# A change to a kernel

A Trainium2 kernel in Tile. Each change is traced through the code before it is run; then its result is given, and at the end why.

## The inputs

From the reference program:

~~~python
D_MODEL = 1024
BATCH = 1
SEQ = 256
DEPTH = 1
HEAD_DIM = 64
MOBA_HEADS = 8
MOBA_WIDTH = MOBA_HEADS * HEAD_DIM
MOBA_BLOCK = 256
MOBA_TOPK = 3
MOBA_Q_CHUNK = 16
DIFF_HEADS = 4
DIFF_QK_DIM = HEAD_DIM
DIFF_V_DIM = 2 * HEAD_DIM
DIFF_WIDTH = DIFF_HEADS * DIFF_V_DIM
MIX_WIDTH = MOBA_WIDTH + DIFF_WIDTH
IN_SPLITS = (MOBA_WIDTH, MOBA_WIDTH, MOBA_WIDTH,
             DIFF_HEADS * 2 * DIFF_QK_DIM, DIFF_HEADS * 2 * DIFF_QK_DIM, DIFF_WIDTH)
IN_COLS = sum(IN_SPLITS)
ATTN_Q_BLOCK = 128
ROPE_THETA = 10000.0
EPS = 1e-6
NEG_INF = -1e30
PEER_HEADS = 8
PEER_NKEYS = 128
PEER_EXPERTS = PEER_NKEYS * PEER_NKEYS
PEER_DK = 256
PEER_HALF = PEER_DK // 2
PEER_TOPK = 16
PEER_TOK_CHUNK = 128
kernel_name = "hymba_moba_diffattn_peer_layer"
_drawn_inputs = setup_inputs
def setup_inputs(seed: int = 0) -> dict:
    key = jax.random.key(seed)
    ks = jax.random.split(key, 20)
    f32 = jnp.float32
    def nrm(k, shape, scale):
        return jax.random.normal(k, shape, f32) * scale
    def gain(k, shape):
        return 1.0 + 0.01 * jax.random.normal(k, shape, f32)
    L = DEPTH
    return {
        "x": jax.random.normal(ks[0], (BATCH, SEQ, D_MODEL), f32),
        "attn_norm": gain(ks[1], (L, D_MODEL)),
        "w_in": nrm(ks[2], (L, D_MODEL, IN_COLS), D_MODEL ** -0.5),
        "q_norm_moba": gain(ks[3], (L, HEAD_DIM)),
        "k_norm_moba": gain(ks[4], (L, HEAD_DIM)),
        "q_norm_diff": gain(ks[5], (L, 2, DIFF_QK_DIM)),
        "k_norm_diff": gain(ks[6], (L, 2, DIFF_QK_DIM)),
        "lambda_q1": nrm(ks[7], (L, DIFF_QK_DIM), 0.1),
        "lambda_k1": nrm(ks[8], (L, DIFF_QK_DIM), 0.1),
        "lambda_q2": nrm(ks[9], (L, DIFF_QK_DIM), 0.1),
        "lambda_k2": nrm(ks[10], (L, DIFF_QK_DIM), 0.1),
        "moba_out_gain": gain(ks[11], (L, MOBA_HEADS, HEAD_DIM)),
        "diff_out_gain": gain(ks[12], (L, DIFF_HEADS, DIFF_V_DIM)),
        "w_out": nrm(ks[13], (L, MIX_WIDTH, D_MODEL), MIX_WIDTH ** -0.5),
        "ffn_norm": gain(ks[14], (L, D_MODEL)),
        "peer_query": nrm(ks[15], (L, D_MODEL, PEER_HEADS * PEER_DK), D_MODEL ** -0.5),
        "peer_sub_keys": nrm(ks[16], (L, PEER_HEADS, 2, PEER_NKEYS, PEER_HALF), PEER_HALF ** -0.5),
        "peer_down": nrm(ks[17], (L, PEER_EXPERTS, D_MODEL), D_MODEL ** -0.5),
        "peer_up": nrm(ks[18], (L, PEER_EXPERTS, D_MODEL), (PEER_HEADS * PEER_TOPK) ** -0.5),
    }
def setup_inputs(seed=0):
    import zlib
    import numpy as np
    out = dict(_drawn_inputs(seed))
    spreads = {}
    factors = {'attn_norm': 4.422,
     'q_norm_moba': 8.0,
     'k_norm_moba': 8.0,
     'q_norm_diff': 8.0,
     'k_norm_diff': 8.0,
     'lambda_k1': 29.152,
     'lambda_q2': 26.11,
     'lambda_k2': 38.515,
     'moba_out_gain': 50.525,
     'diff_out_gain': 64.0,
     'ffn_norm': 64.0,
     'lambda_q1': 8.0}
    for name, (base, spread) in spreads.items():
        noise = np.random.default_rng([zlib.crc32(name.encode()), seed]).standard_normal(out[name].shape)
        drawn = base * np.exp(spread * noise) if base else spread * noise
        out[name] = __import__('jax').numpy.asarray(drawn.astype(out[name].dtype))
    for name, factor in factors.items():
        out[name] = (out[name] * factor).astype(out[name].dtype)
    return out
~~~

## The kernel

This version passes the check below.

~~~python
import math
from contextlib import ExitStack
import numpy as np
import concourse.bass as bass
import concourse.tile as tile
from concourse import mybir
from concourse._compat import with_exitstack
FT = mybir.dt.float32
BF = mybir.dt.bfloat16
I32 = mybir.dt.int32
U32 = mybir.dt.uint32
AF = mybir.ActivationFunctionType
OP = mybir.AluOpType
AX = mybir.AxisListType
PSUM = bass.MemoryType.PSUM
P = 128
T = 256
NT = 2
D = 1024
KC = D // P
HD = 64
EPS = 1e-6
NKEY = 128
TOPK = 16
PH = 8
NSEL = PH * TOPK
NEG = -1e30
LAM0 = 0.8 - 0.6 * math.exp(-0.3 * 0)
PAIRS = [(a, b) for a in range(TOPK) for b in range(TOPK) if (a + 1) * (b + 1) <= TOPK]
NCAND = len(PAIRS)
RUNS = ((0, 1, 0, 8), (1, 1, 0, 4), (2, 1, 0, 2), (3, 1, 0, 2), (4, 4, 0, 1),
        (0, 1, 8, 8), (1, 1, 4, 4), (2, 1, 2, 3), (3, 1, 2, 2), (4, 1, 1, 2), (5, 3, 1, 1), (8, 8, 0, 1))
NHALF = 20
SEGS = ((0, 1, 16), (1, 1, 8), (2, 1, 5), (3, 1, 4), (4, 1, 3), (5, 1, 2), (6, 1, 2), (7, 1, 2), (8, 8, 1))
GT = 96
ST = T - GT
RING = 2
RING2 = 2
TRING = 7
JA = 36
WRING = 7
H_R, S_R = (3, 4, 6, 6, 6, 6, 5), 2
N_ACT = 2
OH = 2
@with_exitstack
def hymba_peer_kernel(ctx, tc, xT_d, x_d, an_d, fn_d, fnT_d, win_d, qkg_d, lam_d, og_d, wout_d,
                      wq_d, sk_d, uv_d, dn_d, rope_d, iop_d, outa_d, outb_d):
    nc = tc.nc
    V, S, G, PE = nc.vector, nc.scalar, nc.gpsimd, nc.tensor
    ctx.enter_context(tc.manual_schedule())
    left, right = ExitStack(), ExitStack()
    const = ctx.enter_context(tc.tile_pool(name="const", bufs=1))
    small = ctx.enter_context(tc.tile_pool(name="small", bufs=3))
    psA = ctx.enter_context(tc.tile_pool(name="psA", bufs=5, space=PSUM))
    psP = ExitStack()
    psB = psP.enter_context(tc.tile_pool(name="psB", bufs=3, space=PSUM))
    wts = left.enter_context(tc.tile_pool(name="wts", bufs=WRING))
    gat = ctx.enter_context(tc.tile_pool(name="gat", bufs=RING, side="right"))
    att = right.enter_context(tc.tile_pool(name="att", bufs=1, side="right"))
    aw = right.enter_context(tc.tile_pool(name="aw", bufs=2, side="right"))
    pj = ExitStack()
    pa = pj.enter_context(tc.tile_pool(name="pa", bufs=1, side="right"))
    pw = pj.enter_context(tc.tile_pool(name="pw", bufs=2, side="right"))
    def bcast(dst, src, n):
        nc.sync.dma_start(dst, bass.AP(tensor=src.tensor, offset=src.offset, ap=[[0, P], [1, n]]))
    def load_w(src, between=None):
        hs = []
        for hf in range(2):
            w = wts.tile([P, KC // 2, 512], FT, name="w")
            nc.sync.dma_start(w, src[:, hf * 4:hf * 4 + 4])
            hs.append(w)
            if between and hf == 0:
                between()
        return lambda k: hs[k // 4][:, k % 4]
    def ps():
        return psA.tile([P, 512], FT, name="psA")
    xT = [pa.tile([P, KC, P], FT, name=f"xT{t}") for t in range(NT)]
    x2 = [(att if t else const).tile([P, D], FT, name=f"x{t}") for t in range(NT)]
    an = pa.tile([P, KC], FT, name="an")
    nc.sync.dma_start(xT[0][:, :4], xT_d[0][:, :4])
    nc.scalar.dma_start(an, an_d)
    fnT = const.tile([P, KC], FT, name="fnT")
    rope = pa.tile([P, NT, 2, HD], FT, name="rope")
    qkg = pa.tile([P, 2, 6, HD], FT, name="qkg")
    lamt = pa.tile([P, 4, HD], FT, name="lamt")
    og = att.tile([P, D], FT, name="og")
    fn = att.tile([P, D], FT, name="fn")
    ij = pa.tile([P, P], I32, name="ij")
    G.iota(ij, pattern=[[1, P]], base=0, channel_multiplier=-1)
    ident = const.tile([P, P], FT, name="ident")
    V.tensor_scalar(ident, ij, 0.0, None, op0=OP.is_equal)
    identb = att.tile([P, P], BF, name="identb")
    V.tensor_scalar(identb, ij, 0.0, None, op0=OP.is_equal)
    maskb = att.tile([P, P], BF, name="maskb")
    V.tensor_scalar(maskb, ij, 0.0, NEG, op0=OP.is_gt, op1=OP.mult)
    iota = const.tile([P, NKEY], FT, name="iota")
    G.iota(iota, pattern=[[1, NKEY]], base=0, channel_multiplier=0, allow_small_or_imprecise_dtypes=True)
    def rsqrt(dst, ssq, n, mean):
        v = small.tile([P, n], FT, name="rs_v")
        a = small.tile([P, n], FT, name="rs_a")
        V.tensor_scalar(v, ssq, 1.0 / mean, EPS, op0=OP.mult, op1=OP.add)
        V.tensor_scalar(dst.bitcast(I32), v.bitcast(I32), 1, None, op0=OP.arith_shift_right)
        V.tensor_scalar(dst.bitcast(I32), dst.bitcast(I32), -1, 0x5F3759DF, op0=OP.mult, op1=OP.add)
        for _ in range(3):
            V.tensor_tensor(a, dst, v, op=OP.mult)
            V.scalar_tensor_tensor(a, a, -0.5, dst, op0=OP.mult, op1=OP.mult)
            V.scalar_tensor_tensor(dst, a, 1.5, dst, op0=OP.add, op1=OP.mult)
    def bc(t, n):
        return t[:, :, None].to_broadcast([P, t.shape[1], n])
    r1 = []
    def norm_in(tt):
        junk = aw.tile([P, D], FT, name="junk", tag="ex")
        ss = small.tile([P, 1], FT, name="ss1")
        for h in range(2):
            c = slice(4 * h, 4 * h + 4)
            V.tensor_tensor(xT[tt][:, c], xT[tt][:, c], an[:, c, None].to_broadcast([P, 4, P]), op=OP.mult)
        S.activation(junk, x2[tt], AF.Square, accum_out=ss)
        r = att.tile([P, 1], FT, name=f"r1_{tt}")
        rsqrt(r, ss, 1, D)
        r1.append(r)
    ropeC, ropeS = [], []
    def tables():
        for tt in range(NT):
            c = pa.tile([P, 6, HD], FT, name=f"rC{tt}")
            s = pa.tile([P, 6, HD], FT, name=f"rS{tt}")
            G.tensor_tensor(c, qkg[:, 0], rope[:, tt, 0, None, :].to_broadcast([P, 6, HD]), op=OP.mult)
            G.tensor_tensor(s, qkg[:, 1], rope[:, tt, 1, None, :].to_broadcast([P, 6, HD]), op=OP.mult)
            ropeC.append(c)
            ropeS.append(s)
    nlam = att.tile([P, 1], FT, name="nlam")
    def lambdas():
        le = pa.tile([P, 2], FT, name="le")
        lj = pa.tile([P, HD], FT, name="lj")
        for m in range(2):
            V.scalar_tensor_tensor(lj, lamt[:, 2 * m], 1.0, lamt[:, 2 * m + 1], op0=OP.mult, op1=OP.mult,
                                   accum_out=le[:, m:m + 1])
        S.activation(le, le, AF.Exp)
        V.tensor_tensor(nlam, le[:, 1:2], le[:, 0:1], op=OP.subtract)
        V.tensor_scalar(nlam, nlam, -LAM0, None, op0=OP.add)
        V.tensor_scalar(og[:, 512:], og[:, 512:], 1.0 - LAM0, None, op0=OP.mult)
    scale = HD ** -0.5
    DIFF, MOBA = 0, 1
    GRP = {0: (2, 2), 1: (4, 2), 2: (0, 1), 3: (1, 1)}
    W, qk, vals, pend, soft, outs, mixT = {}, {}, {}, {}, {}, {}, {}
    def proj(ci, tt):
        if ci not in W:
            W[ci] = load_w(win_d[ci])
        p = psB.tile([P, 512], FT, name="psB")
        for k in range(KC):
            PE.matmul(p, lhsT=xT[tt][:, k], rhs=W[ci](k), start=(k == 0), stop=(k == KC - 1))
        if ci >= 4:
            v = att.tile([P, 512], FT, name=f"v{ci}_{tt}")
            S.activation(v, p, AF.Copy, scale=r1[tt])
            vals[ci - 4, tt] = v
            return
        pr = pw.tile([P, 8, HD], FT, name="pr")
        S.activation(pr.rearrange("p h d -> p (h d)"), p, AF.Copy, scale=r1[tt])
        sq = aw.tile([P, 8, HD], FT, name="sq")
        S.activation(sq.rearrange("p h d -> p (h d)"), p, AF.Square, scale=r1[tt])
        ss = small.tile([P, 8], FT, name="ssq")
        V.tensor_reduce(ss, sq, axis=AX.X, op=OP.add)
        rs = small.tile([P, 8], FT, name="rsq")
        rsqrt(rs, ss, 8, HD)
        g0, n = GRP[ci]
        nh = 8 // n
        o = aw.tile([P, 8, HD], FT, name="qo")
        t = pw.tile([P, 8, HD], FT, name="qt")
        prv, ov, tv = (a.rearrange("p (h m) d -> p h m d", m=n) for a in (pr, o, t))
        for m in range(n):
            for hf in range(2):
                a = slice(hf * 32, hf * 32 + 32)
                b = slice(32 - hf * 32, 64 - hf * 32)
                G.tensor_tensor(tv[:, :, m, a], prv[:, :, m, b],
                                ropeS[tt][:, None, g0 + m, a].to_broadcast([P, nh, 32]), op=OP.mult)
            V.tensor_tensor(ov[:, :, m], prv[:, :, m],
                            ropeC[tt][:, None, g0 + m, :].to_broadcast([P, nh, HD]), op=OP.mult)
        G.tensor_tensor(o, o, t, op=OP.add)
        V.tensor_tensor(o, o, bc(rs, HD), op=OP.mult)
        pend[ci, tt] = o
    def turn(ci, tt):
        of = pend.pop((ci, tt)).rearrange("p h d -> p (h d)")
        pt = ps().rearrange("p (a b) -> p a b", b=P)
        for b in range(4):
            PE.transpose(pt[:, b], of[:, b * P:(b + 1) * P], ident)
        q = att.tile([P, 4, P], FT, name=f"qk{ci}_{tt}" if ci % 2 else f"qk{ci}")
        S.copy(q, pt)
        qk[ci, tt] = q
    def scores(tt, grp):
        cq = 2 * grp
        qT = qk[cq, tt]
        nk = (tt + 1) * P
        hb = 512 // nk
        ex = aw.tile([P, 8, nk], FT, name="ex")
        mx = small.tile([P, 8], FT, name="mx")
        z = small.tile([P, 8], FT, name="z")
        for b0 in range(0, 8, 2 * hb):
            pss = [ps().rearrange("p (a b) -> p a b", b=nk) for _ in range(2)]
            for j in range(hb):
                for par in range(2):
                    hd = b0 + 2 * j + par
                    p = pss[par]
                    rows = slice(64 * par, 64 * par + 64)
                    if tt:
                        PE.matmul(p[:, j, :P], lhsT=qT[rows, hd // 2], rhs=qk[cq + 1, 0][rows, hd // 2],
                                  start=True, stop=True)
                    PE.matmul(p[:, j, tt * P:], lhsT=identb, rhs=maskb, start=True, stop=False)
                    PE.matmul(p[:, j, tt * P:], lhsT=qT[rows, hd // 2], rhs=qk[cq + 1, tt][rows, hd // 2],
                              start=False, stop=True)
            for par in range(2):
                m = mx[:, b0 + par:b0 + 2 * hb:2]
                V.tensor_reduce(m, pss[par], axis=AX.X, op=OP.max)
                V.tensor_scalar(m, m, -scale, None, op0=OP.mult)
                for j in range(hb):
                    hd = b0 + 2 * j + par
                    S.activation(ex[:, hd], pss[par][:, j], AF.Exp, scale=scale, bias=mx[:, hd:hd + 1],
                                 accum_out=z[:, hd:hd + 1])
        rz = small.tile([P, 8], FT, name="rz")
        V.reciprocal(rz, z)
        if grp == DIFF:
            cf = small.tile([P, 4], FT, name="cf")
            rzv = rz.rearrange("p (h m) -> p h m", m=2)
            V.tensor_scalar(cf, rzv[:, :, 1], nlam, None, op0=OP.mult)
            for h in range(4):
                V.tensor_scalar(ex[:, 2 * h], ex[:, 2 * h], rz[:, 2 * h:2 * h + 1], None, op0=OP.mult)
                V.scalar_tensor_tensor(ex[:, 2 * h], ex[:, 2 * h + 1], cf[:, h:h + 1], ex[:, 2 * h],
                                       op0=OP.mult, op1=OP.add)
        soft[tt, grp] = ex, rz
    def probsT(tt, grp):
        ex, rz = soft.pop((tt, grp))
        nm, step = (4, 2) if grp == DIFF else (8, 1)
        nb = tt + 1
        blocks = [(h, kb) for h in range(nm) for kb in range(nb)]
        pT = att.tile([P, nm * nb, P], FT, name="pT", tag="pT")
        for i0 in range(0, len(blocks), 4):
            pt = ps().rearrange("p (a b) -> p a b", b=P)
            for j, (h, kb) in enumerate(blocks[i0:i0 + 4]):
                PE.transpose(pt[:, j], ex[:, h * step, kb * P:(kb + 1) * P], ident)
            S.copy(pT[:, i0:i0 + 4], pt)
        soft[tt, grp] = pT, rz
    def attend(tt, grp):
        pT, rz = soft.pop((tt, grp))
        nm, dv = (4, 128) if grp == DIFF else (8, 64)
        nb = tt + 1
        po = ps().rearrange("p (a b) -> p a b", b=dv)
        for h in range(nm):
            for kb in range(nb):
                PE.matmul(po[:, h], lhsT=pT[:, h * nb + kb],
                          rhs=vals[grp, kb][:, h * dv:(h + 1) * dv], start=(kb == 0), stop=(kb == nb - 1))
        o = aw.tile([P, nm, dv], FT, name="ao", tag="qo")
        sq = aw.tile([P, nm, dv], FT, name="sq")
        ss = small.tile([P, nm], FT, name="ssq")
        rs = small.tile([P, nm], FT, name="rsq")
        if grp == DIFF:
            S.copy(o, po)
            V.tensor_scalar(sq, o, 2.0 ** 67, -2.0 ** 67, op0=OP.min, op1=OP.max)
            S.activation(sq, sq, AF.Square, scale=2.0 ** -8)
            V.tensor_reduce(ss, sq, axis=AX.X, op=OP.add)
            fin = small.tile([P, nm], FT, name="fin")
            V.tensor_scalar(fin, ss, 2.0 ** 112, None, op0=OP.is_lt)
            V.tensor_scalar(ss, ss, 2.0 ** 112, None, op0=OP.min)
            rsqrt(rs, ss, nm, dv * 2.0 ** -16)
            V.tensor_tensor(rs, rs, fin, op=OP.mult)
        else:
            V.tensor_tensor(o, po, bc(rz, dv), op=OP.mult)
            S.activation(sq, o, AF.Square)
            V.tensor_reduce(ss, sq, axis=AX.X, op=OP.add)
            rsqrt(rs, ss, nm, dv)
        c0 = 512 * (1 - grp)
        V.tensor_tensor(o, o, bc(rs, dv), op=OP.mult)
        of = o.rearrange("p h d -> p (h d)")
        V.tensor_tensor(of, of, og[:, c0:c0 + 512], op=OP.mult)
        outs[tt, grp] = of
    def mixturn(tt, grp):
        of = outs.pop((tt, grp))
        pt = ps().rearrange("p (a b) -> p a b", b=P)
        for b in range(4):
            PE.transpose(pt[:, b], of[:, b * P:(b + 1) * P], ident)
        mt = att.tile([P, 4, P], FT, name=f"mT{grp}")
        S.copy(mt, pt)
        mixT[tt, grp] = mt
    wops = {}
    def wout(tt, grp):
        for n in range(2):
            if (tt, grp) == (0, MOBA):
                W["o", n] = load_w(wout_d[n])
            if grp == MOBA:
                wops[tt, n] = psB.tile([P, 512], FT, name="psB") if 2 * tt + n < 3 else ps()
            for i in range(4):
                k = i + 4 * (1 - grp)
                PE.matmul(wops[tt, n], lhsT=mixT[tt, grp][:, i], rhs=W["o", n](k),
                          start=(k == 0), stop=(k == KC - 1))
    xn, xgT, r2 = {}, {}, {}
    xnTd = const.tile([P, KC, ST], FT, name="xnTd")
    x2T = const.tile([P, KC, ST], FT, name="x2T")
    def resid(tt):
        for n in range(2):
            c = slice(n * 512, (n + 1) * 512)
            V.tensor_tensor(x2[tt][:, c], wops.pop((tt, n)), x2[tt][:, c], op=OP.add)
        xgT[tt] = rt1.tile([P, KC, P], FT, name=f"xgT{tt}")
        for c0 in range(0, KC, 4):
            pt = ps().rearrange("p (a b) -> p a b", b=P)
            for b in range(4):
                PE.transpose(pt[:, b], x2[tt][:, (c0 + b) * P:(c0 + b + 1) * P], ident)
            V.tensor_tensor(xgT[tt][:, c0:c0 + 4], pt, fnT[:, c0:c0 + 4, None].to_broadcast([P, 4, P]), op=OP.mult)
            if tt:
                S.copy(x2T[:, c0:c0 + 4, :P], pt)
            else:
                S.copy(x2T[:, c0:c0 + 4, P:], pt[:, :, GT:])
    def norm(tt):
        junk = aw.tile([P, D], FT, name="junk", tag="ex")
        ss = small.tile([P, 1], FT, name="ss1")
        S.activation(junk, x2[tt], AF.Square, accum_out=ss)
        r2[tt] = const.tile([P, 1], FT, name=f"r2_{tt}")
        rsqrt(r2[tt], ss, 1, D)
        xn[tt] = const.tile([P, D], FT, name="xn0") if tt == 0 else aw.tile([P, D], FT, name="xn1", tag="ex")
        V.scalar_tensor_tensor(xn[tt], x2[tt], r2[tt], fn, op0=OP.mult, op1=OP.mult)
    def turnx(tt):
        for c0 in range(0, KC, 4):
            pt = ps().rearrange("p (a b) -> p a b", b=P)
            for b in range(4):
                PE.transpose(pt[:, b], xn[tt][:, (c0 + b) * P:(c0 + b + 1) * P], ident)
            if tt:
                S.copy(xnTd[:, c0:c0 + 4, :P], pt)
            else:
                S.copy(xnTd[:, c0:c0 + 4, P:], pt[:, :, GT:])
    A, B = 0, 1
    def more():
        nc.sync.dma_start(xT[0][:, 4:], xT_d[0][:, 4:])
    W[2] = load_w(win_d[2], more)
    nc.scalar.dma_start(x2[0], x_d[0:P])
    nc.scalar.dma_start(rope, rope_d)
    bcast(qkg, qkg_d, 2 * 6 * HD)
    norm_in(A)
    tables()
    W[3] = load_w(win_d[3])
    nc.sync.dma_start(xT[1], xT_d[1])
    nc.sync.dma_start(x2[1], x_d[P:])
    proj(2, A)
    norm_in(B)
    proj(3, A)
    proj(2, B)
    turn(2, A)
    bcast(og, og_d, D)
    bcast(lamt, lam_d, 4 * HD)
    bcast(fn, fn_d, D)
    nc.sync.dma_start(fnT, fnT_d)
    proj(5, A)
    turn(3, A)
    scores(A, MOBA)
    turn(2, B)
    proj(3, B)
    lambdas()
    proj(0, A)
    probsT(A, MOBA)
    attend(A, MOBA)
    proj(5, B)
    turn(3, B)
    proj(1, A)
    turn(0, A)
    mixturn(A, MOBA)
    proj(0, B)
    proj(4, A)
    turn(1, A)
    scores(A, DIFF)
    proj(1, B)
    turn(0, B)
    probsT(A, DIFF)
    attend(A, DIFF)
    proj(4, B)
    turn(1, B)
    pj.close()
    rt1 = left.enter_context(tc.tile_pool(name="rt1", bufs=1))
    rt = left.enter_context(tc.tile_pool(name="rt", bufs=2))
    wout(A, MOBA)
    mixturn(A, DIFF)
    wout(A, DIFF)
    resid(A)
    scores(B, MOBA)
    norm(A)
    scores(B, DIFF)
    iop = rt1.tile([P, NCAND], FT, name="iop")
    bcast(iop, iop_d, NCAND)
    sk = rt1.tile([P, 2 * PH, NKEY], FT, name="sk")
    nc.scalar.dma_start(sk, sk_d)
    eid = const.tile([P, NSEL], I32, name="eid")
    gate = [const.tile([P, NSEL], FT, name=f"gate{t}") for t in range(NT)]
    ef = [const.tile([P, NSEL], FT, name=f"ef{t}") for t in range(NT)]
    qs, scs, rs1 = {}, {}, {}
    def query(tt, c4):
        if tt == 0:
            W["q", c4] = load_w(wq_d[c4])
        w = W["q", c4]
        q = rt.tile([P, 4, P], FT, name="qs")
        p = ps().rearrange("p (a b) -> p a b", b=P)
        for c in range(4):
            for k in range(KC):
                PE.matmul(p[:, c], lhsT=w(k)[:, c * P:(c + 1) * P], rhs=xgT[tt][:, k], start=(k == 0), stop=(k == KC - 1))
        S.copy(q, p)
        qs[tt, c4] = q
    def keys(tt, c4):
        sc = rt.tile([P, 4, NKEY], FT, name="sc")
        p = ps().rearrange("p (a b) -> p a b", b=NKEY)
        q = qs.pop((tt, c4))
        for c in range(4):
            PE.matmul(p[:, c], lhsT=q[:, c], rhs=sk[:, c4 * 4 + c], start=True, stop=True)
        S.activation(sc.rearrange("p a b -> p (a b)"), p.rearrange("p a b -> p (a b)"), AF.Copy, scale=r2[tt])
        scs[tt, c4] = sc
    def sums(eng, dst, src, runs):
        o = 0
        for a0, na, b0, nb in runs:
            d = dst[:, :, o:o + na * nb]
            if na == 1:
                eng.tensor_tensor(d, src[:, :, 1, b0:b0 + nb], src[:, :, 0, a0:a0 + 1].to_broadcast([P, 2, nb]), op=OP.add)
            else:
                eng.tensor_tensor(d, src[:, :, 0, a0:a0 + na], src[:, :, 1, b0:b0 + 1].to_broadcast([P, 2, na]), op=OP.add)
            o += na * nb
    def route1(tt, c4):
        sc = scs.pop((tt, c4))
        ts_ = rt.tile([P, 2, 2, TOPK], FT, name="tops")
        ti = rt.tile([P, 2, 2, TOPK], U32, name="topi")
        s2 = rt.tile([P, 4, NKEY], FT, name="s2")
        hm = [(ts_[:, n // 2, n % 2], ti[:, n // 2, n % 2], sc[:, n], s2[:, n]) for n in range(4)]
        for t, i, a, b in hm:
            V.max(t[:, :8], a)
        for t, i, a, b in hm:
            V.max_index(i[:, :8], t[:, :8], a)
        for t, i, a, b in hm:
            V.match_replace(b, t[:, :8], a, -3.0e38)
        for t, i, a, b in hm:
            V.max(t[:, 8:], b)
        for t, i, a, b in hm:
            V.max_index(i[:, 8:], t[:, 8:], b)
        tf = rt.tile([P, 2, 2, TOPK], FT, name="tf")
        V.tensor_copy(tf, ti)
        V.tensor_scalar(tf[:, :, 0], tf[:, :, 0], float(NKEY), None, op0=OP.mult)
        cs = rt.tile([P, 2, NCAND], FT, name="cs")
        ci = rt.tile([P, 2, NCAND], FT, name="ci")
        sums(G, ci, tf, RUNS)
        sums(V, cs, ts_, [(a0, na, 0, nb) for a0, na, nb in SEGS])
        best = rt.tile([P, 2, TOPK], FT, name="best")
        pos = rt.tile([P, 2, TOPK], U32, name="pos")
        s3 = rt.tile([P, 2, NCAND], FT, name="s3")
        for h in range(2):
            V.max(best[:, h, :8], cs[:, h])
        for h in range(2):
            V.max_index(pos[:, h, :8], best[:, h, :8], cs[:, h])
        for h in range(2):
            V.match_replace(s3[:, h], best[:, h, :8], cs[:, h], -3.0e38)
        for h in range(2):
            V.max(best[:, h, 8:], s3[:, h])
        for h in range(2):
            V.max_index(pos[:, h, 8:], best[:, h, 8:], s3[:, h])
        posf = rt.tile([P, 2, TOPK], FT, name="posf")
        V.tensor_copy(posf, pos)
        hits = []
        for k0, n in ((0, NHALF), (8, NCAND)):
            e = rt.tile([P, 2, 8, n], FT, name=f"hit{k0}")
            V.tensor_tensor(e, iop[:, None, None, :n].to_broadcast([P, 2, 8, n]),
                            posf[:, :, k0:k0 + 8, None].to_broadcast([P, 2, 8, n]), op=OP.is_equal)
            for h in range(2):
                G.tensor_tensor(e[:, h], e[:, h], ci[:, h, None, :n].to_broadcast([P, 8, n]), op=OP.mult)
            hits.append(e)
        c0 = c4 * 2 * TOPK
        g = gate[tt][:, c0:c0 + 2 * TOPK].rearrange("p (h k) -> p h k", h=2)
        V.tensor_tensor(g, best, best[:, :, 0:1].to_broadcast([P, 2, TOPK]), op=OP.subtract)
        S.activation(g, g, AF.Exp)
        rs1[tt, c4] = hits, g
    def route2(tt, c4):
        hits, g = rs1.pop((tt, c4))
        c0 = c4 * 2 * TOPK
        fv = ef[tt][:, c0:c0 + 2 * TOPK].rearrange("p (h k) -> p h k", h=2)
        for i, e in enumerate(hits):
            V.tensor_reduce(fv[:, :, 8 * i:8 * i + 8], e, axis=AX.X, op=OP.add)
        if tt == 0:
            V.tensor_copy(eid[:, c0:c0 + 2 * TOPK], ef[tt][:, c0:c0 + 2 * TOPK])
        gz = small.tile([P, 2], FT, name="gz")
        V.tensor_reduce(gz, g, axis=AX.X, op=OP.add)
        V.reciprocal(gz, gz)
        V.tensor_tensor(g, g, bc(gz, TOPK), op=OP.mult)
    rows, dots = {}, {}
    rings, made = [gat] * RING, [0]
    def issue():
        while made[0] < NSEL and len(rows) < len(rings):
            k = made[0]
            made[0] += 1
            rows[k] = rings[k % len(rings)].tile([P, 2 * D], FT, name="uv")
            G.indirect_dma_start(out=rows[k][:GT], out_offset=None, in_=uv_d,
                                 in_offset=bass.IndirectOffsetOnAxis(ap=eid[:GT, k:k + 1], axis=0))
    def finish(k):
        uv, h = rows.pop(k), dots.pop(k)
        w = small.tile([P, 1], FT, name="wv")
        V.tensor_tensor(w[:GT], h[:GT], gate[0][:GT, k:k + 1], op=OP.mult)
        if k % 2 == 0 and ng[0] == ST:
            V.scalar_tensor_tensor(x2[0][:GT], uv[:GT, D:], w[:GT], x2[0][:GT], op0=OP.mult, op1=OP.add)
        else:
            S.activation(uv[:GT, D:], uv[:GT, D:], AF.Copy, scale=w[:GT])
            G.tensor_tensor(x2[0][:GT], x2[0][:GT], uv[:GT, D:], op=OP.add)
        issue()
    def slots():
        issue()
        for k in range(NSEL):
            if k:
                finish(k - 1)
            h = small.tile([P, 1], FT, name="hdot")
            V.scalar_tensor_tensor(rows[k][:GT, :D], rows[k][:GT, :D], 1.0, xn[0][:GT], op0=OP.mult, op1=OP.mult,
                                   accum_out=h[:GT])
            S.activation(h[:GT], h[:GT], AF.Gelu)
            dots[k] = h
            yield k
        finish(NSEL - 1)
        nc.scalar.dma_start(outa_d, x2[0][:GT])
        while True:
            yield NSEL
    slot = slots()
    done = [0]
    def gather(n):
        for _ in range(n):
            next(slot)
            done[0] += 1
    halves, nh, ng = [], [0], [0]
    def weight(j, n=1):
        return halves[0][:, j:j + n] if j < JA else halves[1][:, j - JA:j - JA + n]
    def hidden(n):
        for _ in range(n):
            j, g = nh[0], ng[0]
            if j >= JA * len(halves) and j < JA or j >= NKEY or j >= JA and len(halves) < 2:
                return
            nh[0] += 1
            w = tabs[0].tile([P, KC, P], FT, name="dn", tag="tab")
            nc.sync.dma_start(w, dn_d[j])
            p = ps()
            for k in range(KC):
                PE.matmul(p[:, :ST], lhsT=w[:, k], rhs=xnTd[:, k], start=(k == 0), stop=(k == KC - 1))
            wt = weight(j)[:, 0]
            if g:
                h = tabs[1].tile([P, ST], FT, name="h")
                S.activation(h[:, :g], p[:, :g], AF.Gelu)
            if g < ST:
                S.activation(wt[:, g:], p[:, g:ST], AF.Gelu)
            if g:
                V.tensor_tensor(wt[:, :g], h[:, :g], wt[:, :g], op=OP.mult)
    tabs = []
    query(0, 0)
    probsT(B, MOBA)
    attend(B, MOBA)
    keys(0, 0)
    probsT(B, DIFF)
    attend(B, DIFF)
    mixturn(B, MOBA)
    wout(B, MOBA)
    mixturn(B, DIFF)
    route1(0, 0)
    wout(B, DIFF)
    query(0, 1)
    resid(B)
    norm(B)
    query(1, 0)
    turnx(B)
    turnx(A)
    route2(0, 0)
    keys(0, 1)
    gather(1)
    right.close()
    psP.close()
    gat2 = ctx.enter_context(tc.tile_pool(name="gat2", bufs=RING2, side="right"))
    rings += [gat2] * RING2
    tabs += [ctx.enter_context(tc.tile_pool(name=n, bufs=b, side="right"))
             for n, b in (("tab", TRING), ("hp", 3))]
    wa = ctx.enter_context(tc.tile_pool(name="wa", bufs=1, side="right"))
    halves.append(wa.tile([P, JA, ST], FT, name="wa"))
    ctx.enter_context(left)
    order = [(0, 1), (1, 0), (1, 1), (0, 2), (1, 2), (0, 3), (1, 3)]
    for n, o in enumerate(order):
        if n + 2 < len(order):
            query(*order[n + 2])
        if n + 1 < len(order):
            keys(*order[n + 1])
        hidden(H_R[n])
        route1(*o)
        if n:
            route2(*order[n - 1])
        gather(S_R)
    route2(*order[-1])
    left.close()
    gp = ctx.enter_context(tc.tile_pool(name="gp", bufs=1))
    oh = ctx.enter_context(tc.tile_pool(name="oh", bufs=OH))
    lists = []
    for tt in (1, 0):
        ei = gp.tile([P, NSEL], I32, name="ei")
        li = gp.tile([P, 2, NSEL], I32, name="li")
        lf = gp.tile([P, 2, NSEL], FT, name="lf")
        V.tensor_copy(ei, ef[tt])
        V.tensor_scalar(li[:, 0], ei, 7, None, op0=OP.arith_shift_right)
        V.tensor_scalar(li[:, 1], ei, 127, None, op0=OP.bitwise_and)
        V.tensor_copy(lf, li)
        lt = gp.tile([P, 3, P], FT, name=f"lt{tt}")
        p = ps().rearrange("p (a b) -> p a b", b=P)
        for m in range(3):
            PE.transpose(p[:, m], lf[:, m] if m < 2 else gate[tt], ident)
        S.copy(lt, p[:, :3])
        lists.append(lt)
    psO = ctx.enter_context(tc.tile_pool(name="psO", bufs=1, space=PSUM))
    halves.append(gp.tile([P, NKEY - JA, ST], FT, name="wb"))
    cols = [(0, t) for t in range(P)] + [(1, t) for t in range(GT, P)]
    def onehots(q):
        ab = oh.tile([P, 2, 4, NKEY], FT, name="oab")
        l, t0 = cols[q]
        for m, n in ((1, N_ACT), (0, 4)):
            V.tensor_tensor(ab[:, m, :n], iota[:, None, :].to_broadcast([P, n, NKEY]),
                            lists[l][:, m, t0:t0 + n, None].to_broadcast([P, n, NKEY]), op=OP.is_equal)
        for i in range(N_ACT):
            S.activation(ab[:, 1, i], ab[:, 1, i], AF.Copy, scale=lists[l][:, 2, t0 + i:t0 + i + 1])
        for i in range(N_ACT, 4):
            V.tensor_scalar(ab[:, 1, i], iota, lists[l][:, 1, t0 + i:t0 + i + 1], lists[l][:, 2, t0 + i:t0 + i + 1],
                            op0=OP.is_equal, op1=OP.mult)
        return ab[:, 0], ab[:, 1]
    ahead = [onehots(q) for q in range(0, 4 * OH, 4)]
    for q in range(0, ST, 4):
        a, b = ahead.pop(0)
        p = ps().rearrange("p (a b) -> p a b", b=NKEY)
        for i in range(4):
            PE.matmul(p[:, i], lhsT=a[:, i], rhs=b[:, i], start=True, stop=True)
        if q + 4 * OH < ST:
            ahead.append(onehots(q + 4 * OH))
        for j0, j1, done_ in ((0, JA, True), (JA, nh[0], True), (nh[0], NKEY, False)):
            if j1 > j0:
                o = weight(j0, j1 - j0)[:, :, q:q + 4].rearrange("p j t -> p t j")
                if done_:
                    V.tensor_tensor(o, o, p[:, :, j0:j1], op=OP.mult)
                else:
                    S.copy(o, p[:, :, j0:j1])
        ng[0] = q + 4
        if q % 8 == 4:
            hidden(2)
            gather(1)
    acc = [psO.tile([P, 512], FT, name=f"acc{b}") for b in range(3)]
    s0 = done[0]
    for j in range(NKEY):
        hidden(1)
        u = tabs[0].tile([P, D], FT, name="up", tag="tab")
        nc.sync.dma_start(u, uv_d.rearrange("(i j) d -> j i d", j=NKEY)[j, :, D:])
        w = weight(j)[:, 0]
        for c in range(KC):
            PE.matmul(acc[c // 3][:, (c % 3) * ST:(c % 3 + 1) * ST], lhsT=u[:, c * P:(c + 1) * P], rhs=w,
                      start=(j == 0 and c % 3 == 0), stop=(j == NKEY - 1 and c in (2, 5, 7)))
        gather((j + 1) * (NSEL + 1 - s0) // NKEY + s0 - done[0])
    for b in range(3):
        n = min(3, KC - 3 * b)
        o = x2T[:, 3 * b:3 * b + n]
        V.tensor_tensor(o, acc[b][:, :n * ST].rearrange("p (c t) -> p c t", t=ST), o, op=OP.add)
        nc.sync.dma_start(outb_d[:, 3 * b:3 * b + n], o)
def kernel(x, attn_norm, w_in, q_norm_moba, k_norm_moba, q_norm_diff, k_norm_diff,
           lambda_q1, lambda_k1, lambda_q2, lambda_k2, moba_out_gain, diff_out_gain,
           w_out, ffn_norm, peer_query, peer_sub_keys, peer_down, peer_up):
    import concourse.bacc as bacc
    from concourse.bass_utils import run_bass_kernel_spmd
    f = lambda a: np.asarray(a)
    x2d = f(x)[0]
    order = [3, 4, 0, 1, 5, 2]
    win = f(w_in)[0].reshape(KC, P, 6, 512).transpose(2, 1, 0, 3)[order]
    wout = f(w_out)[0].reshape(KC, P, 2, 512).transpose(2, 1, 0, 3)
    wq = f(peer_query)[0].reshape(KC, P, 4, 512).transpose(2, 1, 0, 3)
    sk = f(peer_sub_keys)[0].reshape(2 * PH, NKEY, 128).transpose(2, 0, 1)
    uv = np.concatenate([f(peer_down)[0], f(peer_up)[0]], axis=1)
    dn = f(peer_down)[0].reshape(NKEY, NKEY, KC, P).transpose(1, 3, 2, 0)
    qkg = np.concatenate([f(q_norm_moba), f(k_norm_moba), f(q_norm_diff)[0], f(k_norm_diff)[0]], axis=0)
    qkg = np.stack([qkg, np.concatenate([qkg[:, 32:], qkg[:, :32]], axis=1)])
    lam = np.concatenate([f(lambda_q1), f(lambda_k1), f(lambda_q2), f(lambda_k2)], axis=0)
    og = np.concatenate([f(moba_out_gain).reshape(-1), f(diff_out_gain).reshape(-1)])
    inv = 1.0 / (np.float32(10000.0) ** (np.arange(0, HD, 2, dtype=np.float32) / np.float32(HD)))
    ang = np.arange(T, dtype=np.float32)[:, None] * inv[None, :].astype(np.float32)
    cos, sin = np.cos(ang).astype(np.float32), np.sin(ang).astype(np.float32)
    rope = np.stack([np.concatenate([cos, cos], 1), np.concatenate([-sin, sin], 1)], axis=1)
    rope = rope.reshape(NT, P, 2, HD).transpose(1, 0, 2, 3)
    flat = {p: i for i, p in enumerate(PAIRS)}
    iop = np.array([flat[a, b] for a0, na, b0, nb in RUNS for a in range(a0, a0 + na) for b in range(b0, b0 + nb)],
                   np.float32)
    ins = [
        ("xT", x2d.T.reshape(KC, P, NT, P).transpose(2, 1, 0, 3)),
        ("x", x2d),
        ("an", f(attn_norm)[0].reshape(KC, P).T),
        ("fn", f(ffn_norm)[0]),
        ("fnT", f(ffn_norm)[0].reshape(KC, P).T),
        ("win", win),
        ("qkg", qkg),
        ("lam", lam),
        ("og", og),
        ("wout", wout),
        ("wq", wq),
        ("sk", sk),
        ("uv", uv),
        ("dn", dn),
        ("rope", rope),
        ("iop", iop),
    ]
    nc = bacc.Bacc("TRN2", target_bir_lowering=False, num_devices=1)
    arrays, args = {}, []
    for name, a in ins:
        a = np.ascontiguousarray(a)
        arrays[f"in_{name}_dram"] = a
        args.append(nc.dram_tensor(f"in_{name}_dram", a.shape, mybir.dt.from_np(a.dtype), kind="ExternalInput").ap())
    args.append(nc.dram_tensor("out_0_dram", (GT, D), FT, kind="ExternalOutput").ap())
    args.append(nc.dram_tensor("out_1_dram", (P, KC, ST), FT, kind="ExternalOutput").ap())
    with tile.TileContext(nc) as tc:
        hymba_peer_kernel(tc, *args)
    r = run_bass_kernel_spmd(nc, [arrays], core_ids=[0])
    top, rest = r.results[0]["out_0_dram"], r.results[0]["out_1_dram"]
    rest = rest.transpose(2, 1, 0).reshape(ST, D)
    return np.concatenate([top, rest[P:], rest[:P]], axis=0).reshape(1, T, D)
~~~

## The check

Each version is built for the chip and then run in the instruction-level simulator with its race detector on. The run must end, and the outputs must be finite and agree with the reference within bounds. A version can fail by a data race, a semaphore race, a deadlock, NaN or inf, wrong values, a read of memory that it has not written, or a refusal by the build. The simulator fills memory that was never written with NaN and refuses most reads of bytes that still belong to an earlier tile. Tile gives a tile its slot at its first write; tiles of one tag take their slots in the order in which the code first writes them, while other ready work may be reordered; a deadlock over slots is found when the kernel is built.

## Change 1, to the kernel above

~~~diff
--- before.py
+++ after.py
@@ -32,16 +32,20 @@
         (0, 1, 8, 8), (1, 1, 4, 4), (2, 1, 2, 3), (3, 1, 2, 2), (4, 1, 1, 2), (5, 3, 1, 1), (8, 8, 0, 1))
 NHALF = 20
 SEGS = ((0, 1, 16), (1, 1, 8), (2, 1, 5), (3, 1, 4), (4, 1, 3), (5, 1, 2), (6, 1, 2), (7, 1, 2), (8, 8, 1))
-GT = 96
+GT = 88
 ST = T - GT
+T0D = P - GT
 RING = 2
-RING2 = 2
+RING2 = 1
+RING3 = 1
 TRING = 7
-JA = 36
+JA = 44
 WRING = 7
-H_R, S_R = (3, 4, 6, 6, 6, 6, 5), 2
+H_R, S_R, H_L = (3, 5, 6, 6, 7, 7, 7), 3, 3
 N_ACT = 2
 OH = 2
+H_O = (1, 1, 2)
+U_END = 4
 @with_exitstack
 def hymba_peer_kernel(ctx, tc, xT_d, x_d, an_d, fn_d, fnT_d, win_d, qkg_d, lam_d, og_d, wout_d,
                       wq_d, sk_d, uv_d, dn_d, rope_d, iop_d, outa_d, outb_d):
@@ -387,7 +391,7 @@
     ef = [const.tile([P, NSEL], FT, name=f"ef{t}") for t in range(NT)]
     qs, scs, rs1 = {}, {}, {}
     def query(tt, c4):
-        if tt == 0:
+        if ("q", c4) not in W:
             W["q", c4] = load_w(wq_d[c4])
         w = W["q", c4]
         q = rt.tile([P, 4, P], FT, name="qs")
@@ -477,13 +481,14 @@
         V.tensor_reduce(gz, g, axis=AX.X, op=OP.add)
         V.reciprocal(gz, gz)
         V.tensor_tensor(g, g, bc(gz, TOPK), op=OP.mult)
-    rows, dots = {}, {}
+    rows, dots, pool = {}, {}, {}
     rings, made = [gat] * RING, [0]
     def issue():
-        while made[0] < NSEL and len(rows) < len(rings):
+        while made[0] < NSEL and rings:
             k = made[0]
             made[0] += 1
-            rows[k] = rings[k % len(rings)].tile([P, 2 * D], FT, name="uv")
+            pool[k] = rings.pop(0)
+            rows[k] = pool[k].tile([P, 2 * D], FT, name="uv")
             G.indirect_dma_start(out=rows[k][:GT], out_offset=None, in_=uv_d,
                                  in_offset=bass.IndirectOffsetOnAxis(ap=eid[:GT, k:k + 1], axis=0))
     def finish(k):
@@ -495,6 +500,7 @@
         else:
             S.activation(uv[:GT, D:], uv[:GT, D:], AF.Copy, scale=w[:GT])
             G.tensor_tensor(x2[0][:GT], x2[0][:GT], uv[:GT, D:], op=OP.add)
+        rings.append(pool.pop(k))
         issue()
     def slots():
         issue()
@@ -509,15 +515,14 @@
             yield k
         finish(NSEL - 1)
         nc.scalar.dma_start(outa_d, x2[0][:GT])
-        while True:
-            yield NSEL
+        yield NSEL
     slot = slots()
     done = [0]
     def gather(n):
-        for _ in range(n):
+        for _ in range(min(n, NSEL + 1 - done[0])):
             next(slot)
             done[0] += 1
-    halves, nh, ng = [], [0], [0]
+    halves, nh, ng, nu = [], [0], [0], [0]
     def weight(j, n=1):
         return halves[0][:, j:j + n] if j < JA else halves[1][:, j - JA:j - JA + n]
     def hidden(n):
@@ -526,6 +531,7 @@
             if j >= JA * len(halves) and j < JA or j >= NKEY or j >= JA and len(halves) < 2:
                 return
             nh[0] += 1
+            nu[0] += 1
             w = tabs[0].tile([P, KC, P], FT, name="dn", tag="tab")
             nc.sync.dma_start(w, dn_d[j])
             p = ps()
@@ -568,8 +574,25 @@
              for n, b in (("tab", TRING), ("hp", 3))]
     wa = ctx.enter_context(tc.tile_pool(name="wa", bufs=1, side="right"))
     halves.append(wa.tile([P, JA, ST], FT, name="wa"))
+    lst = ctx.enter_context(tc.tile_pool(name="lst", bufs=1, side="right"))
     ctx.enter_context(left)
-    order = [(0, 1), (1, 0), (1, 1), (0, 2), (1, 2), (0, 3), (1, 3)]
+    lists = {}
+    def turnlist(tt):
+        t0 = 0 if tt else GT
+        n = P - t0
+        lt = lst.tile([P, 3, n], FT, name=f"lt{tt}")
+        ei = lst.tile([P, n], I32, name="ei")
+        li = lt.bitcast(I32)
+        p = ps().rearrange("p (a b) -> p a b", b=P)
+        PE.transpose(p[:, 0], ef[tt], ident)
+        PE.transpose(p[:, 1], gate[tt], ident)
+        V.tensor_copy(ei, p[:, 0, t0:])
+        S.copy(lt[:, 2], p[:, 1, t0:])
+        V.tensor_scalar(li[:, 0], ei, 7, None, op0=OP.arith_shift_right)
+        V.tensor_scalar(li[:, 1], ei, 127, None, op0=OP.bitwise_and)
+        V.tensor_copy(lt[:, :2], li[:, :2])
+        lists[tt] = lt
+    order = [(0, 1), (1, 0), (1, 1), (1, 2), (1, 3), (0, 2), (0, 3)]
     for n, o in enumerate(order):
         if n + 2 < len(order):
             query(*order[n + 2])
@@ -579,29 +602,19 @@
         route1(*o)
         if n:
             route2(*order[n - 1])
+            if order[n - 1] == (1, 3):
+                turnlist(1)
         gather(S_R)
+    hidden(H_L)
     route2(*order[-1])
+    turnlist(0)
     left.close()
     gp = ctx.enter_context(tc.tile_pool(name="gp", bufs=1))
+    halves.append(gp.tile([P, NKEY - JA, ST], FT, name="wb"))
     oh = ctx.enter_context(tc.tile_pool(name="oh", bufs=OH))
-    lists = []
-    for tt in (1, 0):
-        ei = gp.tile([P, NSEL], I32, name="ei")
-        li = gp.tile([P, 2, NSEL], I32, name="li")
-        lf = gp.tile([P, 2, NSEL], FT, name="lf")
-        V.tensor_copy(ei, ef[tt])
-        V.tensor_scalar(li[:, 0], ei, 7, None, op0=OP.arith_shift_right)
-        V.tensor_scalar(li[:, 1], ei, 127, None, op0=OP.bitwise_and)
-        V.tensor_copy(lf, li)
-        lt = gp.tile([P, 3, P], FT, name=f"lt{tt}")
-        p = ps().rearrange("p (a b) -> p a b", b=P)
-        for m in range(3):
-            PE.transpose(p[:, m], lf[:, m] if m < 2 else gate[tt], ident)
-        S.copy(lt, p[:, :3])
-        lists.append(lt)
+    rings += [ctx.enter_context(tc.tile_pool(name="gat3", bufs=RING3))] * RING3
     psO = ctx.enter_context(tc.tile_pool(name="psO", bufs=1, space=PSUM))
-    halves.append(gp.tile([P, NKEY - JA, ST], FT, name="wb"))
-    cols = [(0, t) for t in range(P)] + [(1, t) for t in range(GT, P)]
+    cols = [(1, t) for t in range(P)] + [(0, t) for t in range(T0D)]
     def onehots(q):
         ab = oh.tile([P, 2, 4, NKEY], FT, name="oab")
         l, t0 = cols[q]
@@ -614,6 +627,9 @@
             V.tensor_scalar(ab[:, 1, i], iota, lists[l][:, 1, t0 + i:t0 + i + 1], lists[l][:, 2, t0 + i:t0 + i + 1],
                             op0=OP.is_equal, op1=OP.mult)
         return ab[:, 0], ab[:, 1]
+    nu[0], u0, s0 = 0, nh[0], done[0]
+    def pace():
+        gather(max(0, s0 + nu[0] * (NSEL + 1 - s0) // (2 * NKEY - u0 - U_END) - done[0]))
     ahead = [onehots(q) for q in range(0, 4 * OH, 4)]
     for q in range(0, ST, 4):
         a, b = ahead.pop(0)
@@ -630,11 +646,9 @@
                 else:
                     S.copy(o, p[:, :, j0:j1])
         ng[0] = q + 4
-        if q % 8 == 4:
-            hidden(2)
-            gather(1)
+        hidden(H_O[q // 4 % len(H_O)])
+        pace()
     acc = [psO.tile([P, 512], FT, name=f"acc{b}") for b in range(3)]
-    s0 = done[0]
     for j in range(NKEY):
         hidden(1)
         u = tabs[0].tile([P, D], FT, name="up", tag="tab")
@@ -643,7 +657,8 @@
         for c in range(KC):
             PE.matmul(acc[c // 3][:, (c % 3) * ST:(c % 3 + 1) * ST], lhsT=u[:, c * P:(c + 1) * P], rhs=w,
                       start=(j == 0 and c % 3 == 0), stop=(j == NKEY - 1 and c in (2, 5, 7)))
-        gather((j + 1) * (NSEL + 1 - s0) // NKEY + s0 - done[0])
+        nu[0] += 1
+        pace()
     for b in range(3):
         n = min(3, KC - 3 * b)
         o = x2T[:, 3 * b:3 * b + n]
~~~

### Trace

1. Hunks in order.
- Constants: GT 88, ST 168, T0D 40, RING2 1, RING3 1, JA 44, new H_R, S_R 3, H_L 3, H_O, U_END 4. Touches xnTd, x2T, wa, wb, acc0..2, tag "uv".
- `query`: load condition becomes `("q", c4) not in W`; pool wts, tag "w".
- `issue`/`finish`: `rings` becomes a free list with `pool[k]`.
- `slots`/`gather`: one final yield, count capped at 129.
- `hidden`: counter `nu`.
- New pool lst and `turnlist`: psA tile, `ei`, `lt{tt}`, `li`.
- `order` moves (1,2), (1,3) ahead of (0,2), (0,3); `hidden(H_L)`, `turnlist` calls.
- wb moved, pool gat3 added, old list block removed, `cols` rekeyed.
- `pace` replaces the fixed gathers in both tail loops.

2. Shapes. acc slices reach `3 * ST` = 504 columns of 512, inside one bank. `p[:, :ST]` is 168. `pt[:, :, GT:]` has 40 columns and `x2T[:, c0:c0 + 4, P:]` has 168 − 128 = 40. The q loop runs 0..164; q = 124 reads `lists[1]` at 124..127, q = 128 reads `lists[0]` at 0..3, q = 164 at 36..39 of 40. No group of four straddles the lists.

3. Does the gather read `eid` columns before `route2` writes them? `route2(0, c4)` writes columns 32·c4..32·c4+31. Columns 0..31 come before the loop, 32..63 at n = 1, 64..95 at n = 6, 96..127 after the loop. `gather(1)` issues rows 0 and 1, done = 1. From then on three buffers exist (gat twice, gat2 once), and `finish(k-1)` issues up to row k+2. n = 0 runs k = 1..3 and reaches row 5. n = 3 runs k = 10..12, row 14. n = 6 runs k = 19..21, row 23. All lie in columns 0..31, as do the `gate[0][:GT, k]` reads, so the later (0,2), (0,3) cost nothing here.

4. Free list against slots. Rows 0, 1 take gat. `finish(0)` appends gat behind gat2, so row 2 takes gat2 and row 3 takes gat, after row 0's readers are emitted. Each row takes an entry that is free, and the list has two entries for gat, so gat never holds more than 2 live rows, gat2 and gat3 one each. `rings.append(pool.pop(k))` comes after the last read of `uv` in `finish`, which closes the slot question. gat3 joins at done = 22 and is first used at the next `finish`.

5. Weight ring, 7 slots, two tiles per chunk. Query order: (0,0), (0,1), (1,0) before the loop; then (1,1), (1,2), (1,3), (0,2), (0,3) at n = 0..4. Before the change chunk 2 was loaded at (0,2) and read again two calls later. Now q2 loads at n = 1 and q3 at n = 2, and both stay live until n = 3 and 4. Allocation sequence: wo0 a,b; wo1 a,b; q0 a,b; q1 a,b; q2 a,b; q3 a,b. With strict rotation q3b lands on q0a's slot (seven back) and q3a on wo1b's. q0's last reader is `query(1, 0)`, before the loop. At n = 2 the live tiles are q2 and q3, four of seven. No cycle forms.

6. rt ring, 2 slots. "qs": `query(order[n+2])` is written while order[n+1]'s q is live, and order[n]'s was consumed by `keys` on the previous trip. "sc" and "hit" follow the same two-deep pattern, independent of which tt is named. `xgT[0]`, `xgT[1]` sit in rt1 under separate names until `left.close()`, after the last query.

7. `turnlist` data. `order[n - 1] == (1, 3)` holds at n = 5, directly after `route2(1, 3)`; (1,0), (1,1), (1,2) were finished at n = 2, 3, 4, so `ef[1]` and `gate[1]` are complete and normalised. `turnlist(0)` follows `route2(0, 3)`. The transposes write `p[:, 0]` and `p[:, 1]`; only these are read. Indices below 16384 pass the fp32 transpose exactly, then `V.tensor_copy(ei, p[:, 0, t0:])` converts to int32. VectorE reading PSUM is legal.

8. Bank conflict in `turnlist`? `V.tensor_copy(ei, p[:, 0, t0:])` and `S.copy(lt[:, 2], p[:, 1, t0:])` read one bank from two engines. The Trainium skill, "PSUM — Partial Sum Buffer", states that two such readers collide even on disjoint columns. Both operands belong to the single Tile tile `p`, and Tile serialises same-bank pairs of two engines within a tensor; the kernel has no critical section that escapes this. The pair is ordered.

9. In-place conversion. `li = lt.bitcast(I32)` aliases `lt`. Two `tensor_scalar` ops write `li[:, 0]` and `li[:, 1]`; `V.tensor_copy(lt[:, :2], li[:, :2])` reads and writes identical 4-byte elements at identical addresses. The Trainium skill, "VectorE: DVE Perf Modes", warns about partial overlap; here each port writes only the element it has just read. `lt[:, 2]` is a disjoint range written by ScalarE. All three rows are written before `onehots`. The tag "ei" has one slot of 512 bytes; the second `ei` waits on the first's two readers, emitted earlier. The removed block carried only the tile dependencies that `turnlist` now recreates.

10. `hidden` counts. Sum of H_R = 41, plus H_L = 44 = JA, so u0 = 44 and all of wa holds Gelu values (g = 0). In the q loop `(JA, nh[0], True)` is empty at q = 0; `S.copy` fills wb columns 0..3 for j = 44..127. `hidden(1)` then makes j = 44 with g = 4: multiply on `[:g]`, Gelu on `[g:]`. 42 trips of (1, 1, 2) give 56, nh = 100. At q = 164, g = 168 = ST and only the multiply path runs. In the last loop `hidden(1)` at trip j makes row 100 + j until 127 at j = 27, always ahead of `weight(j)`.

11. Does `pace` reach the output DMA? s0 = 22; denominator 256 − 44 − 4 = 208; numerator factor 107. First call: nu = 1, target 22, no gather. End of q loop: nu = 56, 22 + 5992 // 208 = 50. Final nu = 56 + 28 + 128 = 212; at 208 the target is 129, at j = 123. The 129th `next` runs `finish(127)`, the `outa_d` store and `yield NSEL`. Later calls are capped by `min(n, NSEL + 1 - done[0])` = 0, so the generator is never exhausted.

12. Space, bytes per partition. Routing phase, old: wa 36·640 = 23040, gat2 16384, total 39424. New: wa 44·672 = 29568, gat2 8192, lst 1536 + 480 + 512 = 2528, xnTd and x2T +512, hp +96, total 40896; growth 1472. Tail phase, old: wb 58880, lists 5632, plus 39424 = 103936. New: wb 56448, gat3 8192, plus 40896 = 105536; growth 1600. Tail total: const 24640 (x0 4096, xn0 4096, xnTd and x2T 10752, ident and iota 1024, eid, gate, ef 2560, small items near 100 gives 22630, which corrects the first figure), gat 16384, tab 28672, hp 2016, oh 8192, wa, wb, gat2, gat3, lst 104928, small about 1500: near 184300, below 208 KiB. Routing phase: const 22630, small 1500, wts 57344, rt1 16600, rt about 23000, gat 16384, tab 28672, hp 2016, 40288: near 208400 against about 212992, a margin near 4.5 KiB. rt in bytes per slot: 2048·3 + 256·3 + 416·3 + 128·3 + 1280 + 3200 = 13024, doubled 26048, which lifts the total to about 211500. The margin is near 1.5 KiB, thin but positive. PSUM stays 5 + 3 banks.

13. Weighing. No fault certain on every schedule was found. The possible ones rank as: SBUF overflow in the routing phase at build, with about 1.5 KiB estimated to spare; then the bitcast alias in `turnlist`. The riskiest new access is the gather's read of `eid` under the new order, closed by `route2(0, 0)` before `gather(1)` and row 23 as the furthest issued. The version is expected to pass.

Verdict before the run: it passes the check (chance of passing: 66 in 100).

### Result

The version passed the check.

## Why change 1 passed

A near version deadlocked:

~~~text
DeadlockException: Deadlock detected!
Tile uv_3092 (needed by I-3095, InstDMACopy from kernel.py::491) is waiting for a slot of tag 'uv' (without tag= or offset=, a tile's tag is its name) of pool 'gat' (bufs=2); all of that tag's slots are held by uv_2924, uv_3088.
Tile dn_3581 (needed by I-3582, InstDMACopy from kernel.py::534) is waiting for a slot of tag 'tab' of pool 'tab' (bufs=7); all of that tag's slots are held by dn_3368, dn_3383, dn_3424, dn_3454, dn_3495, dn_3510, dn_3551.
If the tiles on a line above must be live at the same time, raise bufs= for their tag or give some of them another tag.
  line 717, in kernel: with tile.TileContext(nc) as tc:
~~~

From that version to this one:

~~~diff
--- before.py
+++ after.py
@@ -482,11 +482,12 @@
         V.reciprocal(gz, gz)
         V.tensor_tensor(g, g, bc(gz, TOPK), op=OP.mult)
-    rows, dots = {}, {}
+    rows, dots, pool = {}, {}, {}
     rings, made = [gat] * RING, [0]
     def issue():
-        while made[0] < NSEL and len(rows) < len(rings):
+        while made[0] < NSEL and rings:
             k = made[0]
             made[0] += 1
-            rows[k] = rings[k % len(rings)].tile([P, 2 * D], FT, name="uv")
+            pool[k] = rings.pop(0)
+            rows[k] = pool[k].tile([P, 2 * D], FT, name="uv")
             G.indirect_dma_start(out=rows[k][:GT], out_offset=None, in_=uv_d,
                                  in_offset=bass.IndirectOffsetOnAxis(ap=eid[:GT, k:k + 1], axis=0))
@@ -500,4 +501,5 @@
             S.activation(uv[:GT, D:], uv[:GT, D:], AF.Copy, scale=w[:GT])
             G.tensor_tensor(x2[0][:GT], x2[0][:GT], uv[:GT, D:], op=OP.add)
+        rings.append(pool.pop(k))
         issue()
     def slots():
~~~

The weakest place is tag 'uv', because the pool list grows while rows are live. The rule comes from the message and the check: a tile waits for a slot of its tag, and the build deadlocks if every such slot's release can come only behind the waiter.

The near version chose `rings[k % len(rings)]`. With [gat, gat, gat2], rows 21 and 22 sat in gat and row 23 in gat2. Once gat3 made the length 4, `finish(21)` issued rows 24 and 25, indices 0 and 1, both gat: three live rows (22, 24, 25) in `bufs=2`. uv_2924, uv_3088 and uv_3092 are likely those rows. Row 22's last reader, `G.tensor_tensor(x2[0][:GT], x2[0][:GT], uv[:GT, D:], op=OP.add)`, is written after row 25's `G.indirect_dma_start` on the same engine, which likely closes the cycle. The 'tab' line is likely a consequence.

The original kernel has the same modulo, but its list grew once, from 2 to 4, with rows 0 and 1 live, so no index moved.

Here `pool[k] = rings.pop(0)` takes only a free entry, and `rings.append(pool.pop(k))` returns it after the row's last read is written. Row 24 takes gat3 and row 25 takes the entry freed by row 21. The deadlock was found at build, so no program reached a chip; this version on a chip is not run.

The trace in hindsight. Step 4 decided it: the free list keeps gat at two live rows, including when gat3 joins at done = 22. Step 13 called the `eid` read the riskiest new access, while the near version failed on the 'uv' slots.

Step 5 is false in "read again two calls later": in the old order `query(1, 2)` is the call directly after `query(0, 2)`. Step 12's "const 24640" was corrected in place to about 22630. Its "rt about 23000" and the margin near 4.5 KiB built on it are also false, and were corrected in place to 26048 and near 1.5 KiB.

Step 8 rested on Tile ordering the two PSUM readers of the tile `p`. Step 12 guessed "small about 1500". The pass settles that the routing phase fits in SBUF and that the simulator accepts the bitcast copy in `turnlist`; chip behaviour is not run.

To carry over. When a ring of pools chosen by `k % len(rings)` changes length mid-loop, list the live rows at the change and the rows issued next, and count those live together per pool against `bufs`. A free list that holds no more entries for a pool than its `bufs` and returns an entry only after the row's last read keeps that count within `bufs`.
